# A change to a kernel

A Trainium2 kernel in raw Bass. Each change is traced through the code before it is run; then its result is given, and at the end why.

## The inputs

From the reference program:

~~~python
D_MODEL = 1024
BATCH = 1
SEQ = 256
DEPTH = 2
DEC_BATCH = 8
DEC_SEQ = 1
PAST_LEN = 2048
PAGE_SIZE = 128
HEAD_DIM = 64
D_A = 3 * D_MODEL // 8
D_B = D_MODEL // 4
D_C = D_MODEL - D_A - D_B
N_HEADS_B = D_B // HEAD_DIM
CONV_A = 3
CONV_C = 31
CHUNK = 128
D_IN = 3 * D_A + 2 * D_B + 2 * D_C
D_PLE = 256
D_FF = 11 * D_MODEL // 4
N_EXPERTS = 8
TOP_K = 2
D_EXPERT = 2 * D_MODEL
N_DENSE = (DEPTH + 1) // 2
N_MOE = DEPTH // 2
EPS = 1e-6
kernel_name = 'hybrid_conv_chunkmlp_conformer_decoder_step'
_drawn_inputs = setup_inputs
def setup_inputs(seed: int = 0) -> dict:
    key = jax.random.key(seed)
    ks = iter(jax.random.split(key, 40))
    f32 = jnp.float32
    def nrm(shape, scale):
        return jax.random.normal(next(ks), shape, f32) * scale
    def gain(shape):
        return 1.0 + nrm(shape, 0.05)
    return {
        'x_prompt': nrm((BATCH, SEQ, D_MODEL), 1.0),
        'x_sample': nrm((DEC_BATCH, DEC_SEQ, D_MODEL), 1.0),
        'state_conv_a': nrm((DEPTH, DEC_BATCH, CONV_A - 1, D_A), 1.0),
        'state_conv_c': nrm((DEPTH, DEC_BATCH, CONV_C - 1, D_C), 1.0),
        'p_prompt': nrm((DEPTH, BATCH, SEQ, D_PLE), 1.0),
        'p_sample': nrm((DEPTH, DEC_BATCH, DEC_SEQ, D_PLE), 1.0),
        'g_mix': gain((DEPTH, D_MODEL)),
        'w_in': nrm((DEPTH, D_MODEL, D_IN), D_MODEL ** -0.5),
        'w_conv_a': nrm((DEPTH, CONV_A, D_A), CONV_A ** -0.5),
        'w_s': nrm((DEPTH, N_HEADS_B, CHUNK, CHUNK), CHUNK ** -0.5),
        'b_s': 1.0 + nrm((DEPTH, N_HEADS_B, CHUNK), 0.1),
        'g_ln_b': gain((DEPTH, D_B)),
        'b_ln_b': nrm((DEPTH, D_B), 0.02),
        'w_conv_c': nrm((DEPTH, CONV_C, D_C), CONV_C ** -0.5),
        'b_conv_c': nrm((DEPTH, D_C), 0.02),
        'g_ln_c': gain((DEPTH, D_C)),
        'b_ln_c': nrm((DEPTH, D_C), 0.02),
        'g_out': gain((DEPTH, D_MODEL)),
        'w_o': nrm((DEPTH, D_MODEL, D_MODEL), D_MODEL ** -0.5),
        'g_ffn': gain((DEPTH, D_MODEL)),
        'w_ff_gate': nrm((N_DENSE, D_MODEL, D_FF), D_MODEL ** -0.5),
        'w_ff_up': nrm((N_DENSE, D_MODEL, D_FF), D_MODEL ** -0.5),
        'w_ff_down': nrm((N_DENSE, D_FF, D_MODEL), D_FF ** -0.5),
        'w_router': nrm((N_MOE, D_MODEL, N_EXPERTS), D_MODEL ** -0.5),
        'w_ex_gate': nrm((N_MOE, N_EXPERTS, D_MODEL, D_EXPERT), D_MODEL ** -0.5),
        'w_ex_up': nrm((N_MOE, N_EXPERTS, D_MODEL, D_EXPERT), D_MODEL ** -0.5),
        'w_ex_down': nrm((N_MOE, N_EXPERTS, D_EXPERT, D_MODEL), D_EXPERT ** -0.5),
        'g_ple': gain((DEPTH, D_MODEL)),
        'w_ple_gate': nrm((DEPTH, D_MODEL, D_MODEL), D_MODEL ** -0.5),
        'w_ple_proj': nrm((DEPTH, D_PLE, D_MODEL), D_PLE ** -0.5),
        'g_final': gain((D_MODEL,)),
    }
def setup_inputs(seed=0):
    import zlib
    import numpy as np
    out = dict(_drawn_inputs(seed))
    spreads = {}
    factors = {'b_ln_b': 2.878, 'b_ln_c': 2.879, 'g_ple': 5.619}
    for name, (base, spread) in spreads.items():
        noise = np.random.default_rng([zlib.crc32(name.encode()), seed]).standard_normal(out[name].shape)
        drawn = base * np.exp(spread * noise) if base else spread * noise
        out[name] = __import__('jax').numpy.asarray(drawn.astype(out[name].dtype))
    for name, factor in factors.items():
        out[name] = (out[name] * factor).astype(out[name].dtype)
    return out
~~~

## The kernel

This version passes the check below. Parts that the changes do not touch are left out, as marked.

~~~python
from contextlib import ExitStack, nullcontext
import concourse.bass as bass
from concourse import mybir
F32 = mybir.dt.float32
F32R = mybir.dt.float32r
I32 = mybir.dt.int32
ALU = mybir.AluOpType
ACT = mybir.ActivationFunctionType
AX_X = mybir.AxisListType.X
P = 128
D_MODEL, SEQ, DEPTH, NB = 1024, 256, 2, 8
HEAD = 64
D_A, D_B = 3 * D_MODEL // 8, D_MODEL // 4
D_C = D_MODEL - D_A - D_B
TAPS_A, TAPS_C = 3, 31
D_PLE, D_FF, N_EXP, D_EXP = 256, 11 * D_MODEL // 4, 8, 2 * D_MODEL
EPS = 1e-6
T = SEQ + NB
KD = D_MODEL // P
CA, CB, CC = D_A // P, D_B // P, D_C // P
NHEAD = D_B // HEAD
CHUNKS = SEQ // P
KF, KE, KP = D_FF // P, D_EXP // P, D_PLE // P
# ... lines 24 to 30 left out
PRE_MOE = (2 * (KD * (3 * CA + 2 * CB + 2 * CC) + KP * KD + KD * KD) + 3 * KF * KD + KD * KD) // WBLOCKS
# ... lines 32 to 59 left out
GROUPS = (range(CA), range(CA, CA + CB), range(CA + CB, KD))
ROW_ORDER = [k for g in GROUP_ORDER for k in GROUPS[g]]
LAST_BANKS = (2, 4, 3, 5, 6, 7, 0, 1)
assert UNIT_SLOTS % RING == 0 and PRE_MOE % RING == 0 and UNIT_Q % SPLITS == 0 and KF % 2 == 0
PAR = {}
_at = 0
for _name, _n in (("g_mix", KD), ("g_ln_b", CB), ("b_ln_b", CB), ("b_conv_c", CC), ("g_ln_c", CC),
                  ("b_ln_c", CC), ("g_out", KD), ("g_ffn", KD), ("g_ple", KD), ("g_final", KD),
                  ("w_conv_a", CA * TAPS_A), ("w_conv_c", CC * TAPS_C), ("b_s", CB * P), ("w00", CB),
# ... lines 69 to 72 left out
NST_A, NST_C = CA * NB * (TAPS_A - 1), CC * NB * (TAPS_C - 1)
N_ZC, N_ZAB = 2 * CC, 3 * CA + 2 * CB
BASE = []
_at = 0
for _l in range(DEPTH):
    _b = {}
    for _name, _n in (("zc", N_ZC), ("zab", N_ZAB), ("pp", KD), ("wo", KD),
# ... lines 80 to 83 left out
    BASE.append(_b)
BANKS = 4
_k = {"zc": KD, "zab": KD, "pp": KP, "wo": KD, "ff": KD, "down": KH, "ff2": KD, "down2": KH, "ple": KD}
NEED = []
_t = 0
for _b in BASE:
    _ends = sorted((v, n) for n, v in _b.items())
    for _i, (_v, _n) in enumerate(_ends):
        _stop = _ends[_i + 1][0] if _i + 1 < len(_ends) else _v + KD
        for _c in range(_v, _stop):
            _t += _k[_n]
            NEED.append(-(-_t // QBLOCKS))
DENSE_Q = PRE_MOE * QUARTERS
# ... lines 97 to 103 stand in the diff
SPLIT_Q = [q for q in range(DENSE_Q) if not in_fp32(q)]
SPLIT_AT = -len(SPLIT_Q) % SPLITS
def splits(q):
    return sum(s < q for s in SPLIT_Q)
def dense_quarters(chunk):
    return splits(min(NEED[chunk] + AHEAD, DENSE_Q))
def tail_quarters(k):
    return min(k + 1 + AHEAD, TAIL_SLOTS * QUARTERS)
def build(nc, wstream, x_in, p_in, par_in, state_in, y_out, a_prompt, a_sample, c_prompt, c_sample, v_sample):
    xn_rows = nc.dram_tensor("xn_rows", [T, ROW], F32, kind="Internal").ap()
    y_rows = nc.dram_tensor("y_rows", [1 + UNITS * CAP, D_MODEL], F32, kind="Internal").ap()
    with ExitStack() as ctx:
        def sb(name, shape, dt=F32):
            return ctx.enter_context(nc.sbuf_tensor(name, shape, dt))
        def sem(name):
            return ctx.enter_context(nc.semaphore(name))
# ... lines 120 to 130 left out
        sq = sb("sq", [P, KD, T])
        pp = sb("pp", [P, KD, T])
# ... lines 133 to 135 left out
        sta = sb("sta", [P, CA, NB, TAPS_A - 1])
        stc = sb("stc", [P, CC, NB, TAPS_C - 1])
        xa = sb("xa", [P, CA, NB, TAPS_A])
        xc = sb("xc", [P, CC, NB, TAPS_C])
        apad = sb("apad", [P, CA, TAPS_A - 1 + SEQ])
        cpad = sb("cpad", [P, CC, TAPS_C - 1 + SEQ])
# ... lines 142 to 149 left out
        before = sb("before", [P, P])
        ident = sb("ident", [P, P])
        eps = sb("eps", [P, 1])
        iota = sb("iota", [P, CAP])
        lt8 = sb("lt8", [P, N_EXP, N_EXP])
        cv = sb("cv", [P, CC, T])
        lnb = sb("lnb", [P, CB, T])
        small = sb("small", [P, 1024])
        ycat = work[:, 0:KD * T].rearrange("p (c t) -> p c t", t=T)
        zb = work[:, KD * T:(KD + 2 * CB) * T].rearrange("p (c t) -> p c t", t=T)
        ntok = [work[:, KD * T:KD * T + ROW], gz_tile[:, :, :].rearrange("p c t -> p (c t)")[:, 0:ROW], work[:, 0:ROW]]
        sq_row = sq[:, :, :].rearrange("p c t -> p (c t)")
        g_rows = [t[:, i, :] for t in (pe_in, sig, up, lnb) for i in range(2)]
        onehot = cv[:, :, :].rearrange("p c t -> p (c t)")[:, 0:TT * CAP].rearrange("p (j t) -> p j t", t=CAP)
# ... lines 164 to 190 left out
        assert _s[0] >= 2 * T
# ... lines 192 to 199 left out
        warm = cut(2)
# ... lines 201 to 206 left out
        assert _s[0] <= 1024
# ... lines 208 to 211 left out
        def cols(l, name):
            o, n = PAR[name]
            return par[:, l, o:o + n]
        consts = sem("consts_ready")
        loaded = [sem(f"layer_inputs_loaded_{l}") for l in range(DEPTH)]
        par_loaded = [sem(f"parameters_loaded_{l}") for l in range(DEPTH)]
        x_loaded = [sem(f"x_loaded_{i}") for i in range(2)]
        first_quarter = sem("first_quarter_landed")
        landed = [sem(f"slot_landed_{i}") for i in range(RING)]
        tail_landed = sem("second_tail_slot_landed")
        dense = {n: sem(f"{n}_dense") for n in ("hi", "lo", "used")}
        tail = {n: sem(f"{n}_tail") for n in ("hi", "lo", "used")}
        acc_ready = sem("acc_ready")
        acc_evac = sem("acc_evacuated")
        dve_step = sem("dve_step")
        stored = sem("stored")
        flag_ready = sem("flag_ready")
        sq_sum = sem("squares_summed")
        y_gained, y_pool, y_out_stored = (sem(n) for n in ("y_gained", "y_products_by_gpsimd", "y_out_stored"))
# ... lines 231 to 236 stand in the diff
            "mean", "centred", "squared", "variance", "root_v", "scaled", "ln_b", "vt", "vtok", "mixed",
            "y_c", "y_a", "y_b", "ys_sq", "y_ms", "y_root", "y_normed", "sq_ffn",
            "gh_ple", "sq_ple", "sig_ple", "tails", "w_sT")} for l in range(DEPTH)]
        L[0].update({n: sem(n) for n in ("gh_ffn", "silu", "hid_f32", "hid_hi", "hid", "hid2")})
        L[1].update({n: sem(n) for n in ("y_fin_sq", "y_fin_h")})
        F = {n: sem(n) for n in ("ms_fin", "root_fin", "y_fin", "normed", "turned", "ntok", "logits",
                                 "exp_in", "exp_out", "member", "ranks", "xn_stored", "row_ids",
                                 "cleared", "logits_t", "logits_copied", "roots_turned", "row_scales", "first_scales")}
        pair_landed = sem("pair_rows_landed")
        F.update({n: sem(n) for n in ("early_turned", "early_added", "spread", "last_y", "sums_turned", "h_added", "hi_ple")})
        M = {n: sem(f"{n}_moe") for n in (
            "hi", "lo", "used", "onehot", "indexed", "slot_tok", "rows_landed", "rows_turned", "xg_hi", "xg_lo",
# ... lines 249 to 254 stand in the diff
            for i in range(2):
                c = slice(i * KD // 2, (i + 1) * KD // 2)
                sp.dma_start(h[:, c, :], x_in[:, c, :]).then_inc(x_loaded[i], 16)
            def layer_inputs(l):
                sp.dma_start(sta[:, :, :, :], state_in[l, :, 0:NST_A].rearrange(
                    "p (c b k) -> p c b k", c=CA, b=NB)).then_inc(loaded[l], 16)
                sp.dma_start(stc[:, :, :, :], state_in[l, :, NST_A:NST_A + NST_C].rearrange(
                    "p (c b k) -> p c b k", c=CC, b=NB)).then_inc(loaded[l], 16)
# ... lines 263 to 274 left out
            def wait_consumed(slot):
                qs = range(slot * QUARTERS, (slot + 1) * QUARTERS)
                whole = [q for q in qs if in_fp32(q)]
                if whole:
                    sp.wait_ge(acc_ready, sum(n <= whole[-1] + 1 for n in NEED))
# ... lines 280 to 287 left out
            sp.wait_ge(acc_ready, BASE[0]["pp"] + KD)
            sp.wait_ge(L[0]["glu"], 2 * CC)
# ... lines 290 to 323 left out
            for c in range(0, KD, 4):
# ... lines 325 to 327 left out
                sp.dma_start(y_out[:, c:c + 4, :], ycat[:, c:c + 4, :]).then_inc(y_out_stored, 16)
            sp.wait_ge(y_out_stored, 2 * 16)
        @block.gpsimd
        def _(pool):
            for d, t in ones.items():
                pool.memset(t[:, :], 1.0 / d).then_inc(consts, 1)
            pool.memset(eps[:, :], EPS).then_inc(consts, 1)
# ... lines 335 to 339 left out
            pool.memset(cpad[:, :, 0:TAPS_C - 1], 0.0).then_inc(consts, 1)
# ... lines 341 to 353 left out
            for l in range(DEPTH):
# ... lines 355 to 359 left out
                pool.wait_ge(S["glu"], 2 * CC)
                pool.dma_start(c_prompt[l], cpad[:, :, SEQ:SEQ + TAPS_C - 1]).then_inc(stored, 16)
                pool.dma_start(c_sample[l], xc[:, :, :, :]).then_inc(stored, 16)
                pool.wait_ge(S["ln_b"], CB)
                pool.dma_start(v_sample[l], lnb[:, :, SEQ:T]).then_inc(stored, 16)
                pool.wait_ge(S["y_a"], 1)
                pool.dma_start(a_prompt[l], apad[:, :, SEQ:SEQ + TAPS_A - 1]).then_inc(stored, 16)
# ... lines 367 to 394 left out
            def sum_rows(ids, units, landed_before):
                for i in range(2):
                    if i:
                        pool.wait_ge(pair_landed, landed_before + 16 * TT)
                    for j in range(TT):
                        pool.indirect_dma_start(out=y_sum[j][0:TOKS[j], :], out_offset=None,
                                                in_=y_rows[0:1 + units * CAP, :],
                                                in_offset=bass.IndirectOffsetOnAxis(ap=ids[0:TOKS[j], i, j:j + 1], axis=0),
                                                compute_op=ALU.add if i else ALU.bypass).then_inc(pair_landed, 16)
# ... lines 404 to 422 left out
            for k in range(KD - Y_POOL, KD):
                pool.tensor_tensor(ycat[:, k, :], ycat[:, k, :], rstd[:, :], ALU.mult).then_inc(y_pool, 1)
# ... lines 425 to 477 left out
        def experts(pe, S, first, end):
# ... lines 479 to 520 left out
            with nullcontext(first) if last_unit else pe.Fori(first, end) as u:
                for q in range(UNIT_Q):
# ... lines 523 to 534 left out
                    for i in range(2):
                        cols_ = slice(i * 512, (i + 1) * 512)
                        if q < DOWN_Q0:
                            k, last = 2 * (r % 4) + i, KD - 1
                            out, xh, xl = bank[2 * (n % 2) + r // 4], xg_hi[:, k, :], xg_lo[:, k, :]
                        else:
                            k, last = q - DOWN_Q0, KE - 1
# ... lines 542 to 564 left out
        def _(pe):
# ... lines 566 to 568 left out
            def project_fp32(first_chunk, n_chunks, rows, waits=None, order=None):
                for i in range(n_chunks):
                    c = first_chunk + i
                    if c >= BANKS:
                        pe.wait_ge(acc_evac, c - BANKS + 1)
# ... lines 574 to 590 left out
            def project(first_chunk, n_chunks, hi, lo, waits=None, S=dense, after=None, waited=0):
                for i in range(n_chunks):
                    c = first_chunk + i
                    if c >= BANKS:
                        pe.wait_ge(acc_evac, c - BANKS + 1)
# ... lines 596 to 640 left out
            for l in range(DEPTH):
# ... lines 642 to 648 left out
                def projected(first, end):
                    for c in range(first, end):
                        if c < SPLIT_FROM:
                            project_fp32(B["zab"] + c, 1, gz)
                        else:
                            project(B["zab"] + c, 1, *ghs, rows_lo if c == SPLIT_FROM else None, waited=KD * 2 * l)
# ... lines 655 to 754 left out
        def result_rows(act, u, half, y_ready=M["y_tok"]):
            act.wait_ge(M["down"], 2 * u + (half + 1))
            act.wait_ge(M["y_free"], u + 1)
            nc.scalar.activation(y_tok[:, half * 512:(half + 1) * 512], bank[6 + half][:, :],
                                 ACT.Copy, scale=out_scale).then_inc(y_ready, 1)
        def expert_functions(act, S, first, end):
            def high(u, q):
# ... lines 762 to 765 left out
                nc.scalar.activation(whi[:, q % SPLITS, :], quarter_at(q), ACT.Copy).then_inc(S["hi"], 1)
# ... lines 767 to 780 left out
            with nullcontext(first) if last_unit else act.Fori(first, end) as u:
                nc.scalar.activation(warm[:, 0:1], eps[:, :], ACT.Silu)
                for q in range(UNIT_Q):
                    n, r = divmod(q, GROUP_Q)
                    if r == 2 and 1 <= n <= NG:
                        act.wait_ge(S["turned"], NG * u + n)
                        nc.scalar.activation(hexp_hi[:, 4 * n - 4:4 * n, :].rearrange("p c t -> p (c t)"),
                                             bank[4][:, :], ACT.Copy).then_inc(S["hexp_hi"], 1)
# ... lines 789 to 791 left out
                    if q == 2:
# ... lines 793 to 796 left out
                        nc.scalar.activation(out_scale, x_rows[:, D_MODEL:ROW], ACT.Copy, scale=slot_gate[:, 0:1]).then_inc(
                            S["row_scale"], 1)
                    if r == 4 and n < NG:
# ... lines 800 to 804 left out
                        nc.scalar.activation(sg, bank[2 * (n % 2)][:, :], ACT.Silu, scale=row_scale).then_inc(
                            S["silu"], 1)
                    if last_unit and q == SPREAD_Q + 2:
                        act.wait_ge(F["early_turned"], 1)
                        nc.scalar.activation(spread, bank[5][:, 0:T], ACT.Copy).then_inc(F["spread"], 1)
# ... lines 810 to 818 left out
        def _(act):
            def root_of(src, dst, ready, signal):
                act.wait_ge(*ready)
                nc.scalar.activation(dst, src[:, 0:T], ACT.Sqrt, bias=eps[:, :]).then_inc(signal, 1)
            guesses = [0]
            def guess_of(src, dst, half, ready, signal):
                act.wait_ge(*ready)
                nc.scalar.activation(dst, src[:, 0:T], ACT.Abs_reciprocal_sqrt, bias=eps[:, :]).then_inc(guessed, 1)
                guesses[0] += 1
                act.wait_ge(guessed, guesses[0])
                nc.scalar.activation(half, dst, ACT.Square, scale=0.5 ** 0.5).then_inc(signal, 1)
            done_hi = [0]
            def high_upto(n, S=dense):
                for i in range(done_hi[0], n):
                    q = SPLIT_Q[i] if S is dense else (PRE_MOE + N_EXP * UNIT_SLOTS) * QUARTERS + i
                    s = q // QUARTERS
                    if S is not dense and q % QUARTERS == 0:
                        act.wait_ge(tail_landed, 16)
                    if S is dense and (q % QUARTERS == 0 or in_fp32(q - 1)):
                        act.wait_ge(landed[s % RING], 16 * (s // RING + 1))
                    if i >= SPLITS:
                        act.wait_ge(S["used"], i - SPLITS + 2)
                    at = (i + SPLIT_AT if S is dense else i) % SPLITS
                    nc.scalar.activation(whi[:, at, :], quarter_at(q), ACT.Copy).then_inc(S["hi"], 1)
                done_hi[0] = max(done_hi[0], n)
            def embedding_rows(l, k):
                chunk = BASE[l]["pp"] + k
                act.wait_ge(acc_ready, chunk + 1)
                act.wait_ge(acc_evac, chunk)
                if k == 0:
                    act.wait_ge(L[l]["taps"], 1)
                nc.scalar.activation(pp[:, k, :], bank[chunk % BANKS][:, 0:T], ACT.Copy).then_inc(acc_evac, 1)
            def token_rows(j, half, b):
# ... lines 852 to 856 left out
                nc.scalar.activation(ntok[j][0:TOKS[j], half * 512:(half + 1) * 512], bank[b][0:TOKS[j], :],
                                     ACT.Copy).then_inc(F["ntok"], 1)
            def final_rows(k):
                nc.scalar.activation(ycat[:, k, :], h[:, k, :], ACT.Copy, scale=col(0, "g_final", k)).then_inc(y_gained, 1)
            act.wait_ge(consts, 17)
            nc.scalar.activation(warm[:, 0:1], eps[:, :], ACT.Abs_reciprocal_sqrt)
            for k in range(KD):
                if k % 4 == 0:
                    act.wait_ge(x_loaded[k // 4], 16)
                nc.scalar.activation(sq[:, k, :], h[:, k, :], ACT.Square).then_inc(L[0]["sq_mix"], 1)
            for l in range(DEPTH):
                S, B = L[l], BASE[l]
                def high_rows(first, end):
                    for k in range(first, end):
                        act.wait_ge(S["gh_mix"], k + 1)
                        nc.scalar.activation(gh_hi[:, k, :], gz[k], ACT.Copy).then_inc(rows_hi, 1)
# ... lines 873 to 877 left out
                act.wait_ge(loaded[l], 48)
                if l:
                    act.wait_ge(L[l - 1]["tails"], 1)
                nc.scalar.activation(xa[:, :, :, 0:TAPS_A - 1], sta[:, :, :, :], ACT.Copy).then_inc(states_copied, 1)
                nc.scalar.activation(xc[:, :, :, 0:TAPS_C - 1], stc[:, :, :, :], ACT.Copy).then_inc(states_copied, 1)
                for c in range(CC):
# ... lines 884 to 911 stand in the diff
                act.wait_ge(S["centred"], 2)
                nc.scalar.activation(sq[:, CA + CB:KD, :], cv[:, :, :], ACT.Square).then_inc(S["squared"], 1)
                guess_of(bank[5], root[:, :], rstd2[:, :], (S["variance"], 2), S["root_v"])
                nc.scalar.activation(warm[:, 0:1], eps[:, :], ACT.Silu)
                act.wait_ge(S["scaled"], 2)
                for c in range(CC):
                    nc.scalar.activation(ycat[:, CA + CB + c, :], cv[:, c, :], ACT.Silu, bias=col(l, "b_ln_c", c),
                                         scale=col(l, "g_ln_c", c)).then_inc(S["y_c"], 1)
                def square_rows(g, ready):
                    act.wait_ge(*ready)
                    c = slice(GROUPS[g][0], GROUPS[g][-1] + 1)
                    nc.scalar.activation(sq[:, c, :], ycat[:, c, :], ACT.Square).then_inc(S["ys_sq"], 1)
                def group_guess(i, guess, half):
                    guess_of(bank[GROUP_BANKS[GROUP_ORDER[i]]], guess, half, (S["y_ms"], i + 1), S["y_root"])
                square_rows(2, (S["y_c"], CC))
                nc.scalar.activation(warm[:, 0:1], eps[:, :], ACT.Abs_reciprocal_sqrt)
# ... lines 928 to 938 left out
                high_upto(dense_quarters(B["pp"] + KD - 1))
                for k in range(KD):
                    act.wait_ge(S["y_normed"], ROW_ORDER.index(k) + 1)
                    nc.scalar.activation(hid_hi[:, k, :], ycat[:, k, :], ACT.Copy).then_inc(rows_hi, 1)
                for k in range(KD):
                    high_upto(dense_quarters(B["wo"] + k))
                    q = k - (KD - AHEAD)
                    if l and q >= 0:
# ... lines 947 to 949 left out
                        nc.scalar.activation(whi[:, q, :], quarter_at(q), ACT.Copy).then_inc(M["hi"], 1)
                    act.wait_ge(acc_evac, B["wo"] + k + 1)
                    nc.scalar.activation(sq[:, k, :], h[:, k, :], ACT.Square).then_inc(S["sq_ffn"], 1)
                    if l and k == 2:
                        nc.scalar.activation(warm[:, 0:1], eps[:, :], ACT.Sqrt)
# ... lines 955 to 957 left out
                if l == 0:
                    guess_of(bank[4], root[:, :], rstd[:, :], (S["ms"], 2), S["root"])
                    for half, (ff, down, hid) in enumerate((("ff", "down", "hid"), ("ff2", "down2", "hid2"))):
                        for f in range(KH):
                            high_upto(dense_quarters(B[ff] + 2 * f))
                            act.wait_ge(acc_evac, B[ff] + 2 * f + 1)
# ... lines 964 to 967 left out
                            high_upto(dense_quarters(B[ff] + 2 * f + 1))
                            act.wait_ge(S["hid_f32"], n + 1)
                            if half and f == 0:
                                act.wait_ge(acc_evac, B["down"] + KD)
                            nc.scalar.activation(hid_hi[:, f, :], zb[:, 2 + n % 2, :], ACT.Copy).then_inc(S["hid_hi"], 1)
                        for k in range(KD):
                            high_upto(dense_quarters(B[down] + k))
                            if half:
                                act.wait_ge(acc_evac, B[down] + k + 1)
                                nc.scalar.activation(sq[:, k, :], h[:, k, :], ACT.Square).then_inc(S["sq_ple"], 1)
                else:
# ... lines 979 to 983 left out
                    nc.scalar.activation(warm[:, 1:2], eps[:, :], ACT.Exp)
# ... lines 985 to 997 left out
                    for _ in range(AHEAD):
                        act.nop().then_inc(tail["hi"], 1)
                    done_hi[0] = AHEAD
                    for k in range(KD):
                        act.wait_ge(F["h_added"], k + 1)
                        nc.scalar.activation(gh_hi[:, k, :], h[:, k, :], ACT.Copy, scale=col(l, "g_ple", k)).then_inc(
                            F["hi_ple"], 1)
                        nc.scalar.activation(sq[:, k, :], h[:, k, :], ACT.Square).then_inc(S["sq_ple"], 1)
# ... lines 1006 to 1008 left out
                for k in range(KD):
# ... lines 1010 to 1013 left out
                    act.wait_ge(acc_evac, B["ple"] + k + 1)
# ... lines 1015 to 1017 left out
                    if k:
                        act.wait_ge(made, k)
                        nc.scalar.activation(sq[:, k - 1, :], h[:, k - 1, :], ACT.Square).then_inc(done, 1)
# ... lines 1021 to 1023 left out
                nc.scalar.activation(sq[:, KD - 1, :], h[:, KD - 1, :], ACT.Square).then_inc(done, 1)
# ... lines 1025 to 1127 left out
        def expert_rows(dve, link, S, first, end):
# ... lines 1129 to 1160 left out
            with nullcontext(first) if last_unit else dve.Fori(first, end) as u:
                for q in range(UNIT_Q):
# ... lines 1163 to 1179 left out
                    if last_unit:
                        if q == IDS_Q:
                            early_rows(link)
                        for half in range(2):
                            if q == EARLY_Q[half] + 1:
                                for b in range(4):
                                    k = half * 4 + b
                                    dve.wait_ge(F["early_turned"], k + 2)
                                    v.tensor_tensor(h[:, k, :], h[:, k, :], bank[b][:, 0:T], ALU.add).then_inc(
# ... lines 1189 to 1194 left out
        def _(dve):
            steps = [0]
            def link(ins):
                steps[0] += 1
                ins.then_inc(dve_step, 1)
                dve.wait_ge(dve_step, steps[0])
            def tick(ins):
                steps[0] += 1
                ins.then_inc(dve_step, 1)
# ... lines 1204 to 1218 left out
            def sum_square(ready, k):
                if 1 <= k < KD - 1:
# ... lines 1221 to 1224 left out
                    nc.vector.tensor_tensor(sq[:, 0, :], sq[:, 0, :], sq[:, k, :], ALU.add).then_inc(sq_sum, 1)
            def mix_gain(l, k):
                nc.vector.tensor_scalar(gz[k], h[:, k, :], col(l, "g_mix", k), None, ALU.mult).then_inc(L[l]["gh_mix"], 1)
            def reciprocal_root(ready, src, dst=rstd[:, :], guess=root[:, :]):
                dve.wait_ge(*ready)
                link(nc.vector.scalar_tensor_tensor(dst, src[:, 0:T], EPS, dst, ALU.add, ALU.mult))
                link(nc.vector.scalar_tensor_tensor(dst, dst, 1.5, guess, ALU.subtract, ALU.mult, reverse0=True))
            def evacuate(chunk, dst, scale=rstd):
# ... lines 1233 to 1235 left out
                nc.vector.tensor_tensor(dst, bank[chunk % BANKS][:, 0:T], scale[:, :], ALU.mult).then_inc(acc_evac, 1)
            def add_to_h(chunk, k):
                low_upto(splits(NEED[chunk]))
                dve.wait_ge(acc_ready, chunk + 1)
                nc.vector.tensor_tensor(h[:, k, :], h[:, k, :], bank[chunk % BANKS][:, 0:T], ALU.add).then_inc(acc_evac, 1)
                dve.wait_ge(acc_evac, chunk + 1)
# ... lines 1242 to 1247 left out
            for l in range(DEPTH):
# ... lines 1249 to 1251 left out
                    for k in range(first, end):
                        dve.wait_ge(rows_hi, KD * 2 * l + k + 1)
                        nc.vector.tensor_tensor(gh_lo[:, k, :], gz[k], gh_hi[:, k, :].bitcast(F32),
                                                ALU.subtract).then_inc(rows_lo, 1)
                low_rows(0, ROWS_FIRST[l])
                reciprocal_root((S["root"], 1), bank[4])
# ... lines 1258 to 1268 stand in the diff
                        k, newest[0] = taps_done[c], c
                        taps_done[c] += 1
                        src, dst = cpad[:, c, k:k + SEQ], cv[:, c, 0:SEQ]
                        if k == 0:
                            last[c] = tick(nc.vector.tensor_scalar(dst, src, wc[:, c, 0:1], col(l, "b_conv_c", c),
                                                                   ALU.mult, ALU.add))
                        else:
                            dve.wait_ge(dve_step, last[c])
                            last[c] = tick(nc.vector.scalar_tensor_tensor(dst, src, wc[:, c, k:k + 1], dst,
                                                                          ALU.mult, ALU.add))
                for c in range(CC):
                    evacuate(B["zc"] + 2 * c, pp[:, 2 * c, :])
                    if c == 0:
                        dve.wait_ge(states_copied, 2 * l + 2)
                    some_taps(6 if c else 0, c)
                    evacuate(B["zc"] + 2 * c + 1, pp[:, 2 * c + 1, :])
                    some_taps(2 if c else 0, c)
                    dve.wait_ge(S["sigmoid_zc"], c + 1)
                    dve.wait_ge(acc_evac, B["zc"] + 2 * c + 1)
                    nc.vector.tensor_tensor(cpad[:, c, TAPS_C - 1:], pp[:, 2 * c, 0:SEQ], sig[:, c % 2, 0:SEQ],
                                            ALU.mult).then_inc(S["glu"], 1)
                    nc.vector.tensor_tensor(xc[:, c, :, TAPS_C - 1], pp[:, 2 * c, SEQ:T], sig[:, c % 2, SEQ:T],
                                            ALU.mult).then_inc(S["glu"], 1)
# ... lines 1292 to 1297 stand in the diff
                    w = wc.unsqueeze(2).to_broadcast([P, CC, NB, TAPS_C])
                    for c in range(CC):
                        i = nc.vector.tensor_tensor(pv[:, c], xc[:, c], w[:, c], ALU.mult)
                    link(i)
# ... lines 1302 to 1313 stand in the diff
                    [P, CB, T]), ALU.subtract).then_inc(S["centred"], 1)
                wa = cols(l, "w_conv_a").rearrange("p (c k) -> p c k", k=TAPS_A)
                at = B["zab"] + 2 * CB
# ... lines 1317 to 1329 stand in the diff
                        reciprocal_root((S["root_v"], 1), bank[5], rstd2[:, :])
                        dve.wait_ge(S["centred"], 1)
                        nc.vector.tensor_tensor(lnb[:, :, :], lnb[:, :, :], rstd2[:, :].unsqueeze(1).to_broadcast(
                            [P, CB, T]), ALU.mult).then_inc(S["scaled"], 1)
                        low_upto(dense_quarters(at + 1))
                def mix_a(c):
                    evacuate(at + 2 * CA + c, ycat[:, c, :])
                    for k in range(TAPS_A):
                        src, dst = apad[:, c, k:k + SEQ], up[:, 0, 0:SEQ]
                        link(nc.vector.tensor_scalar(dst, src, wa[:, c, 0:1], None, ALU.mult) if k == 0 else
                             nc.vector.scalar_tensor_tensor(dst, src, wa[:, c, k:k + 1], dst, ALU.mult, ALU.add))
                    pv = prod[:, 0:NB * TAPS_A].rearrange("p (b k) -> p b k", k=TAPS_A)
                    link(nc.vector.tensor_tensor(pv, xa[:, c], wa[:, c, :].unsqueeze(1).to_broadcast([P, NB, TAPS_A]),
                                                 ALU.mult))
                    link(nc.vector.tensor_reduce(up[:, 0, SEQ:T], pv, AX_X, ALU.add))
                    dve.wait_ge(acc_evac, at + 2 * CA + c + 1)
                    i = nc.vector.tensor_tensor(ycat[:, c, :], ycat[:, c, :], up[:, 0, :], ALU.mult)
                    if c == CA - 1:
                        i.then_inc(S["y_a"], 1)
# ... lines 1349 to 1355 stand in the diff
                nc.vector.tensor_tensor(cv[:, :, :], cv[:, :, :], bank[4][:, 0:T].unsqueeze(1).to_broadcast([P, CC, T]),
                                        ALU.subtract).then_inc(S["centred"], 1)
                mix_a(1)
                reciprocal_root((S["root_v"], 2), bank[5], rstd2[:, :])
                dve.wait_ge(S["centred"], 2)
                nc.vector.tensor_tensor(cv[:, :, :], cv[:, :, :], rstd2[:, :].unsqueeze(1).to_broadcast([P, CC, T]),
# ... lines 1362 to 1365 left out
                bs = cols(l, "b_s").rearrange("p (c t) -> p c t", t=P)
                for t in range(CHUNKS):
                    for j in range(2):
                        rows = slice(HEAD * j, HEAD * (j + 1))
                        src = bank[6 + t][rows, :].rearrange("p (c j t) -> p j c t", j=2, t=P)[:, j]
                        nc.vector.tensor_tensor(ycat[rows, CA:CA + CB, t * P:(t + 1) * P], src, bs[rows], ALU.add)
                for c in range(CB):
                    i = nc.vector.tensor_scalar(ycat[:, CA + c, SEQ:T], lnb[:, c, SEQ:T], col(l, "w00", c),
                                                bs[:, c, 0:1], ALU.mult, ALU.add)
                link(i)
                dve.wait_ge(S["gelu"], 2 * CB)
                nc.vector.tensor_tensor(ycat[:, CA:CA + CB, :], ycat[:, CA:CA + CB, :], zb[:, CB:2 * CB, :],
                                        ALU.mult).then_inc(S["y_b"], 1)
                dve.wait_ge(S["y_c"], CC)
                dve.wait_ge(S["y_a"], 1)
                dve.wait_ge(S["y_b"], 1)
                def normed_rows(i, dst, guess):
                    g = GROUP_ORDER[i]
                    reciprocal_root((S["y_root"], i + 1), bank[GROUP_BANKS[g]], dst, guess)
                    for c in GROUPS[g]:
                        nc.vector.scalar_tensor_tensor(ycat[:, c, :], ycat[:, c, :], col(l, "g_out", c), dst,
# ... lines 1387 to 1390 left out
                dve.wait_ge(acc_evac, B["wo"])
                for k in range(KD):
                    dve.wait_ge(rows_hi, KD * (2 * l + 1) + k + 1)
                    nc.vector.tensor_tensor(hid_lo[:, k, :], ycat[:, k, :], hid_hi[:, k, :].bitcast(F32),
                                            ALU.subtract).then_inc(rows_lo, 1)
                dve.wait_ge(acc_evac, B["wo"])
                for k in range(KD):
# ... lines 1398 to 1411 left out
                    low_upto(dense_quarters(B["wo"] + k))
                if l == 0:
                    reciprocal_root((S["root"], 2), bank[4])
                if l == 0:
                    def hidden_low(n):
                        dve.wait_ge(S["hid_hi"], n + 1)
                        f = n % KH
                        nc.vector.tensor_tensor(hid_lo[:, f, :], zb[:, 2 + n % 2, :], hid_hi[:, f, :].bitcast(F32),
                                                ALU.subtract).then_inc(S["hid2" if n >= KH else "hid"], 1)
                    for half, (ff, down) in enumerate((("ff", "down"), ("ff2", "down2"))):
                        for f in range(KH):
# ... lines 1423 to 1428 left out
                            low_upto(dense_quarters(B[ff] + 2 * f))
                            evacuate(B[ff] + 2 * f + 1, zb[:, n % 2, :])
                            dve.wait_ge(acc_evac, B[ff] + 2 * f + 2)
                            dve.wait_ge(S["silu"], n + 1)
                            nc.vector.tensor_tensor(zb[:, 2 + n % 2, :], zb[:, n % 2, :], sig[:, n % 2, :],
                                                    ALU.mult).then_inc(S["hid_f32"], 1)
                            if f < KH - 1:
                                low_upto(dense_quarters(B[ff] + 2 * f + 1))
                        hidden_low(half * KH + KH - 1)
                        low_upto(dense_quarters(B[ff] + KF - 1))
# ... lines 1439 to 1444 left out
                else:
# ... lines 1446 to 1452 left out
                    def sum_and_split(turned):
# ... lines 1454 to 1460 left out
                        for k in range(KD):
                            dve.wait_ge(F["sums_turned"], turned + KD if turned else k + 1)
                            nc.vector.tensor_tensor(h[:, k, :], h[:, k, :], bank[LAST_BANKS[k]][:, 0:T],
                                                    ALU.add).then_inc(F["h_added"], 1)
# ... lines 1465 to 1491 left out
                for k in range(KD):
# ... lines 1493 to 1507 left out
                    else:
                        nc.vector.tensor_tensor(h[:, k, :], h[:, k, :], pp[:, k, :], ALU.add).then_inc(S["y_fin_h"], 1)
# ... lines 1510 to 1512 left out
            for k in range(KD - Y_POOL):
                nc.vector.tensor_tensor(ycat[:, k, :], ycat[:, k, :], rstd[:, :], ALU.mult).then_inc(F["y_fin"], 1)
# ... lines 1515 to 1600 left out
~~~

## The check

Each version is built for the chip and then run in the instruction-level simulator with its race detector on. The run must end, and the outputs must be finite and agree with the reference within bounds. A version can fail by a data race, a semaphore race, a deadlock, NaN or inf, wrong values, a read of memory that it has not written, or a refusal by the build. The simulator fills memory that was never written with NaN and refuses most reads of bytes that still belong to an earlier tile.

## Change 1, to the kernel above

~~~diff
--- before.py
+++ after.py
@@ -97,7 +97,9 @@
 WO_FP32 = 3
 FP32_Q = [N_ZC + N_ZAB + KP * KD // QBLOCKS + WO_FP32] * DEPTH
 FP32_FROM = [NEED[_b["zc"]] - 1 for _b in BASE]
-SPLIT_FROM = 9
+SPLIT_FROM = 7
+PAIRS = 9
+ALONE = TAPS_C - 2 * PAIRS
 EARLY_SPLIT = [NEED[_b["zab"] + _c] - 1 for _b in BASE for _c in range(SPLIT_FROM, N_ZAB)]
 def in_fp32(q):
     return q not in EARLY_SPLIT and any(0 <= q - a < n for a, n in zip(FP32_FROM, FP32_Q))
@@ -231,6 +233,8 @@
         late_step = sem("overflow_step")
         rows_hi, rows_lo = sem("high_parts_of_rows"), sem("low_parts_of_rows")
         states_copied = sem("states_copied")
+        paired = sem("tap_products_paired")
+        products_made, products_added = sem("tap_products_made"), sem("tap_products_added")
         guessed = sem("reciprocal_root_guessed")
         L = [{n: sem(f"{n}_{l}") for n in (
             "gh_mix", "sq_mix", "ms", "root", "sigmoid_zc", "glu", "gelu", "taps",
@@ -249,6 +253,7 @@
             "gate", "up", "silu", "htok", "turned", "hexp_hi", "hexp_lo", "down", "y_tok", "y_stored", "y_free", "moves", "first_scale", "row_scale")}
         def quarter_at(q):
             return ring[:, q // QUARTERS % RING, q % QUARTERS * (QBLOCKS * P):(q % QUARTERS + 1) * (QBLOCKS * P)]
+        products = [[sq[:, 2 + 3 * i:5 + 3 * i, 0:SEQ] for i in range(2)], [pp[:, 3 * i:3 + 3 * i, 0:SEQ] for i in range(2)]]
         block = ctx.enter_context(nc.Block())
         @block.sync
         def _(sp):
@@ -884,28 +889,37 @@
                     high_upto(dense_quarters(B["zc"] + 2 * c + 1))
                     act.wait_ge(acc_evac, B["zc"] + 2 * c + 2)
                     nc.scalar.activation(sig[:, c % 2, :], pp[:, 2 * c + 1, :], ACT.Sigmoid).then_inc(S["sigmoid_zc"], 1)
-                    if c == 0:
-                        continue
-                    if c == 1:
-                        act.wait_ge(S["glu"], 2)
-                for c in range(CB):
-                    high_upto(dense_quarters(B["zab"] + c))
+                nc.scalar.activation(warm[:, 0:1], eps[:, :], ACT.Gelu_apprx_tanh)
+                wc = cols(l, "w_conv_c").rearrange("p (c k) -> p c k", k=TAPS_C)
+                def tap_products(m):
+                    if m == 0:
+                        act.wait_ge(S["glu"], 2 * CC)
+                    if m >= 2:
+                        act.wait_ge(products_added, PAIRS * l + m - 1)
+                    for i in range(2):
+                        k = ALONE + 2 * m + i
+                        for c in range(CC):
+                            nc.scalar.activation(products[m % 2][i][:, c, :], cpad[:, c, k:k + SEQ], ACT.Copy,
+                                                 scale=wc[:, c, k:k + 1]).then_inc(products_made, 1)
+                for c in range(2 * CB):
+                    tap_products(c)
                     act.wait_ge(acc_evac, B["zab"] + c + 1)
                     nc.scalar.activation(zb[:, c, :], ycat[:, c, :], ACT.Gelu_apprx_tanh).then_inc(S["gelu"], 1)
-                for c in range(CB, 2 * CB):
-                    high_upto(dense_quarters(B["zab"] + c))
-                    act.wait_ge(acc_evac, B["zab"] + c + 1)
-                    nc.scalar.activation(zb[:, c, :], ycat[:, c, :], ACT.Gelu_apprx_tanh).then_inc(S["gelu"], 1)
+                tap_products(4)
                 high_upto(dense_quarters(B["zab"] + 2 * CB + 1))
                 act.wait_ge(S["centred"], 1)
                 nc.scalar.activation(sq[:, 0:CB, :], lnb[:, :, :], ACT.Square).then_inc(S["squared"], 1)
+                tap_products(5)
                 guess_of(bank[5], root[:, :], rstd2[:, :], (S["variance"], 1), S["root_v"])
+                tap_products(6)
                 act.wait_ge(S["scaled"], 1)
                 for c in range(CB):
                     nc.scalar.activation(lnb[:, c, :], lnb[:, c, :], ACT.Identity, bias=col(l, "b_ln_b", c),
                                          scale=col(l, "g_ln_b", c)).then_inc(S["ln_b"], 1)
                 for c in range(2 * CB + 2, N_ZAB):
                     high_upto(dense_quarters(B["zab"] + c))
+                    if c < 2 * CB + 4:
+                        tap_products(c + 1)
                 act.wait_ge(S["vt"], 1)
                 nc.scalar.activation(vtok[:, :, :].rearrange("p j d -> p (j d)"), bank[5][:, :], ACT.Copy).then_inc(
                     S["vtok"], 1)
@@ -1258,11 +1272,31 @@
                 low_rows(ROWS_FIRST[l], KD)
                 wc = cols(l, "w_conv_c").rearrange("p (c k) -> p c k", k=TAPS_C)
                 last = [0] * CC
+                pair_steps = []
+                for m in range(PAIRS):
+                    pair_steps.append(("pair", m))
+                    if m:
+                        pair_steps.append(("sum", m - 1))
+                pair_steps.append(("sum", PAIRS - 1))
+                def tap_pairs(n):
+                    for _ in range(n):
+                        kind, m = pair_steps.pop(0)
+                        a, b = products[m % 2]
+                        if kind == "pair":
+                            dve.wait_ge(products_made, 2 * CC * (PAIRS * l + m + 1))
+                            nc.vector.tensor_tensor(a, a, b, ALU.add).then_inc(paired, 1)
+                        else:
+                            dve.wait_ge(paired, PAIRS * l + m + 1)
+                            if m:
+                                dve.wait_ge(products_added, PAIRS * l + m)
+                            else:
+                                dve.wait_ge(dve_step, max(last))
+                            nc.vector.tensor_tensor(cv[:, :, 0:SEQ], cv[:, :, 0:SEQ], a, ALU.add).then_inc(products_added, 1)
                 taps_done = [0] * CC
                 newest = [None]
                 def some_taps(n, chunks=CC):
                     for _ in range(n):
-                        open_chunks = [c for c in range(chunks) if taps_done[c] < TAPS_C]
+                        open_chunks = [c for c in range(chunks) if taps_done[c] < ALONE]
                         if not open_chunks:
                             return
                         c = min(open_chunks, key=lambda c: (c == newest[0], taps_done[c]))
@@ -1292,6 +1326,7 @@
                     dve.wait_ge(S["glu"], 2 * c + 2)
                     some_taps(4, c + 1)
                 dve.wait_ge(S["glu"], 2 * CC)
+                some_taps(2)
                 def sample_taps():
                     pv = pp[:, :, :].rearrange("p c t -> p (c t)")[:, 0:CC * NB * TAPS_C].rearrange(
                         "p (c b k) -> p c b k", c=CC, k=TAPS_C)
@@ -1302,12 +1337,13 @@
                     for c in range(CC):
                         i = nc.vector.tensor_reduce(cv[:, c, SEQ:T], pv[:, c], AX_X, ALU.add)
                     link(i)
-                    dve.wait_ge(dve_step, max(last))
+                    dve.wait_ge(products_added, PAIRS * (l + 1))
                     nc.vector.tensor_tensor(cv[:, :, SEQ:T], cv[:, :, SEQ:T], cols(l, "b_conv_c").unsqueeze(
                         2).to_broadcast([P, CC, NB]), ALU.add).then_inc(S["taps"], 1)
                 for c in range(2 * CB):
                     evacuate(B["zab"] + c, ycat[:, c, :])
-                    some_taps(8)
+                    some_taps((4, CC * ALONE, 0, 0)[c])
+                    tap_pairs(2 if c else 1)
                 dve.wait_ge(S["mean"], 1)
                 dve.wait_ge(S["gelu"], CB)
                 nc.vector.tensor_tensor(lnb[:, :, :], zb[:, 0:CB, :], bank[5][:, 0:T].unsqueeze(1).to_broadcast(
@@ -1317,13 +1353,13 @@
                 dve.wait_ge(S["gelu"], 2 * CB)
                 for c in range(CA):
                     evacuate(at + 2 * c, pp[:, 6, :])
-                    some_taps(4 if c else 7)
+                    tap_pairs(2)
                     low_upto(dense_quarters(at + 2 * c))
                     evacuate(at + 2 * c + 1, pp[:, 7, :])
                     dve.wait_ge(acc_evac, at + 2 * c + 2)
                     nc.vector.tensor_tensor(apad[:, c, TAPS_A - 1:], pp[:, 6, 0:SEQ], pp[:, 7, 0:SEQ], ALU.mult)
                     link(nc.vector.tensor_tensor(xa[:, c, :, TAPS_A - 1], pp[:, 6, SEQ:T], pp[:, 7, SEQ:T], ALU.mult))
-                    some_taps(4 if c else 5)
+                    tap_pairs(1 if c == CA - 1 else 2)
                     if c:
                         low_upto(dense_quarters(at + 2 * c + 1))
                     if c == 0:
@@ -1349,7 +1385,7 @@
                     else:
                         link(i)
                     low_upto(dense_quarters(at + 2 * CA + c))
-                some_taps(TAPS_C * CC)
+                assert not pair_steps and taps_done == [ALONE] * CC
                 sample_taps()
                 mix_a(0)
                 dve.wait_ge(S["mean"], 2)
~~~

### Trace

1. Hunks in order.
- Constants: `SPLIT_FROM` 9 to 7, `PAIRS = 9`, `ALONE = 31 - 18 = 13`. `EARLY_SPLIT`, `in_fp32`, `SPLIT_Q` and `SPLIT_AT` move with them.
- Three semaphores: `paired`, `products_made`, `products_added`.
- `products`: views of `sq[:, 2:5]`, `sq[:, 5:8]`, `pp[:, 0:3]`, `pp[:, 3:6]`, columns 0:256.
- ScalarE: a `glu` wait and four `high_upto` calls go. `tap_products` 0..8 are added, reading `cpad` and `wc` and writing `sq`/`pp`.
- VectorE: `tap_pairs` adds products into `cv`. `some_taps` is capped at 13 per chunk, and the counts in the zab loops change. `sample_taps` waits on `products_added`.

2. Quarters. CA=3, CB=2, CC=3, N_ZC=6, N_ZAB=13. `FP32_Q` counts one quarter per zc or zab chunk, so a quarter holds one such chunk. In layer 0 zab starts at quarter 6, and 13..18 are now split (before, 15..18). From 6+13+2+8+44+22+8=103, layer 1 zab starts at 109, with 116..121 split. `high_upto` waits for a landing when `q % QUARTERS == 0 or in_fp32(q - 1)`. Quarter 13 follows fp32 quarter 12, so it waits; quarter 116 follows fp32 quarter 115, so it waits too. `SPLIT_AT` is recomputed from the new length. PE switches by the same name: `if c < SPLIT_FROM`, with the `rows_lo` wait at `c == SPLIT_FROM`. Consistent.

3. Do the removed `high_upto` calls starve anyone? They covered chunks zab 0..3 plus `AHEAD`. The kept `high_upto(dense_quarters(B["zab"] + 2 * CB + 1))` covers more and precedes the later calls. VectorE's first printed low request here is `low_upto(dense_quarters(at + 2 * c))` at zab 4, after sum 3. ScalarE reaches its call after `tap_products(4)`, which needs only sum 2. The body of `evacuate` is partly left out; the printed sibling `add_to_h` asks only `splits(NEED[chunk])`.

4. The removed `act.wait_ge(S["glu"], 2)` kept the c=2 Sigmoid from overwriting `sig[:, 0]` while VectorE reads it for c=0. Is that write free now? ScalarE still waits `acc_evac >= B["zc"] + 6`. VectorE issues that evacuation only after `dve.wait_ge(S["glu"], 2 * c + 2)` at c=0 and c=1. Reaching zc+6 therefore implies glu >= 2, and that read has finished. Closed.

5. The lone taps. At c=0, chunk 0 gets 4. At c=1 it gets 8 more (12), then `some_taps(4, 2)` goes chunk 1, chunk 0 (13), chunk 1, chunk 1. At c=2 chunk 1 gets 8 more (11), and the rest follow. `some_taps(CC * ALONE)` at zab c=1 takes all that remain, so each chunk has taps 0..12, and sum 0 comes after it. `max(last)` then names the final lone tap, and `dve.wait_ge(dve_step, max(last))` orders the read of `cv`. Pair m covers k = 13+2m and 14+2m; m=8 ends at 29, 30. The last slice is `cpad` 30:286, exactly the row end. Every tap occurs once, and the bias once at k=0.

6. Step list: pair0, pair1, sum0, pair2, sum1, ..., pair8, sum7, sum8, which is 18. Pops: 1+2+2+2 = 7 in the zab loop, then 4+4+3 = 11. The assert holds.

7. Counts. Each `tap_products` gives 6 increments. Pair m waits `2 * CC * (PAIRS * l + m + 1)`: 6 for m=0, 54 for m=8, 108 at the end of layer 1. Sum m waits `paired` at 9l+m+1 and, for m>0, `products_added` at 9l+m. ScalarE reuses a buffer at m >= 2 after `products_added` 9l+m-1, which is sum m-2; that sum itself waited for pair m-2, the reader of `b`. For m=2 the value is 1 (sum 0); for m=8 it is 7 (sum 6). Each semaphore has one incrementing engine.

8. Can the cross waits lock? Pair0 needs only m=0, issued before ScalarE waits for zab 0. Pair1 needs m=1, after gelu 0, whose evacuation precedes it. Pair2 needs sum0 and gelu 1; pair3 needs sum1 and gelu 2. m=4 needs sum2, which precedes VectorE's mean wait. m=5 needs `centred` 1 and sum3, and VectorE has both behind it when it waits at pair5. m=6 follows `variance` and sum4; VectorE reaches `root_v` after sum4, and pair6 comes only later. m=7 needs `scaled` 1 and sum5, m=8 needs sum6; each is issued before VectorE's matching pair. VectorE's low request for zab 6 needs ScalarE past m=6; the one for zab 7 needs it past m=7. Pair7 or pair8 precedes each place where a later high part is needed. PE's place for the variance matmul among the projections, and the value of `AHEAD`, are left out. With zab 7 and 8 split, PE needs their parts a little earlier; the printed lines show no cycle.

9. Who else holds `sq[:, 2:8]`? The mix squares are read before `root`, VectorE waits for `root` before any evacuation here, and ScalarE's m=0 waits `S["glu"]` 6, which is later. The square of `lnb` uses `sq[:, 0:2]`, disjoint. The square of `cv` into `sq[:, 5:8]` waits `centred` 2, issued after `sample_taps`. No overlap is left unordered.

10. Who holds `pp[:, 0:6]`? The evacuated zc rows were last read by Sigmoid (ScalarE itself) and the two `glu` products; the same `glu` wait covers them before m=1. zab 4..9 use `pp[:, 6]` and `pp[:, 7]`. `sample_taps` writes `pp` flat 0:744, chunks 0..2, where sum7 read. Same-engine issue order would not suffice by the Trainium skill's VectorE page on consecutive operations, which describes the write-then-read case; here sum8 waited for `products_added` 9l+8, so sum7 had completed. `embedding_rows` waits for `taps`.

11. Readiness of inputs. `cpad` columns 0:30 come from the memset that ScalarE's `consts` wait covers, the rest from `glu`. `wc` columns were already read by VectorE's taps before the last `glu`, so the parameter load is ordered before ScalarE. Layer 1's rewrite of `cpad` follows VectorE's consumption of all layer 0 products.

12. Legality. A Copy activation with a [P,1] scale already appears as `scale=out_scale`; the Trainium skill's ScalarE page allows per-partition scale operands. The VectorE adds are fp32 SBUF tensors of [128, 3, 256] starting on partition 0. No PSUM bank or SBUF allocation is added.

13. `taps` means all of `cv` is final: its add waits `products_added` 9(l+1), and the `link` before it covers the sample columns. The old tap wait is subsumed, since sum0 waited `max(last)`. Values differ only in rounding order and by two chunks moving to the split product.

14. Weighing. The riskiest new access is ScalarE overwriting `sq`/`pp` product buffers while VectorE sums them; `act.wait_ge(products_added, PAIRS * l + m - 1)` closes it. The remaining doubt is a wait cycle through the unprinted PE order around zab 7 and 8. The forecast is a pass.

Verdict before the run: it passes the check (chance of passing: 80 in 100).

### Result

The version passed the check. It also gave the right result on a Trainium2 chip.

## Why change 1 passed

A near version failed with a data race:

~~~text
RaceCondition: Single-core race (core 0)
READ(cv) without proper synchronization with prior op WRITE(cv) which is DVE instruction #69, but this READ is only synchronized with DVE instructions through #66.
Prior Instruction I-7587 : DVE TensorTensor wait:S[dve_step]>=36 out=[dt.float32@cv_set:[[792, 128], [264, 3], [1, 256]]] in=[dt.float32@cv_set:[[792, 128], [264, 3], [1, 256]], dt.float32@sq_set+528:[[2112, 128], [264, 3], [1, 256]]] op=AluOpType.add  update:S[tap_products_added]++1
[cut]
~~~

From that version to this one:

~~~diff
--- before.py
+++ after.py
@@ -1343,8 +1343,6 @@
                 for c in range(2 * CB):
                     evacuate(B["zab"] + c, ycat[:, c, :])
-                    if c == 0:
-                        some_taps(4)
+                    some_taps((4, CC * ALONE, 0, 0)[c])
                     tap_pairs(2 if c else 1)
-                    some_taps(CC * ALONE if c == 1 else 0)
                 dve.wait_ge(S["mean"], 1)
                 dve.wait_ge(S["gelu"], CB)
~~~

The change lets two kinds of update share `cv[:, :, 0:SEQ]`: lone taps, which touch one chunk, and pair sums, which touch all three. A lone tap waits only `dve.wait_ge(dve_step, last[c])`, which counts earlier taps. A sum increments a different semaphore, `products_added`. So every lone tap must come before sum 0, and `some_taps((4, CC * ALONE, 0, 0)[c])` standing ahead of `tap_pairs(2 if c else 1)` ensures this. Sum 0 then waits `dve.wait_ge(dve_step, max(last))`, and later sums wait on `products_added`.

The near version placed `some_taps(CC * ALONE if c == 1 else 0)` after `tap_pairs`. By sum 0 the chunks had 13, 13 and 8 taps: 34 ticks plus the two links of `reciprocal_root` give 36. That is the message's `wait:S[dve_step]>=36` on the add that updates `tap_products_added`. The five remaining taps of chunk 2 followed. The unsynchronized reader is likely the first of them: its wait was still for step 36, which says nothing about sum 0.

The rule comes from the code and the message, and the VectorE page agrees: same-engine queue order does not make a read after a write safe.

The trace in hindsight. The forecast was right. Step 5 decided it: it ran the lone taps by hand, found each chunk stopping at 13, and placed sum 0 after the last of them through `max(last)`. That is the very order the near version lacks. Step 7 closed the sum-to-sum and buffer waits. Step 14 ranked the buffer reuse as riskiest, but that too was closed by its quoted wait.

Step 2 inferred the block size of a quarter and the chunk order, which are not printed in full. Steps 3, 8 and 14 left open the body of `evacuate`, the order of PE's statistics matmuls and `AHEAD`; the pass, in the simulator and on the chip, settles that doubt about a wait cycle.

To carry over. When an accumulation into one buffer is split between two chains on the same VectorE queue, each counting on its own semaphore, check that every update of the first chain is issued before the hand-over wait and that none follows the second chain's first write.
